# SSD layer: pre-normalising the split input tiles between the two halves of the input projection, with wide matmuls and a rescaled z gate in the second half

A Trainium2 kernel in raw Bass, reviewed for correctness before it was run.

## The reference

~~~python
import math
import jax, jax.numpy as jnp
from jax import lax
import numpy as np
D_MODEL = 2048
BATCH = 1
SEQ = 256
DEPTH = 2
N_MIXERS = 2
N_LAYERS_A = (DEPTH + 1) // 2
N_LAYERS_B = DEPTH // 2
NORM_EPS = 1e-6
PLE_DIM = 256
D_FF = -(-8 * D_MODEL // (3 * 256)) * 256
LRU_WIDTH = D_MODEL
LRU_HEADS = 8
LRU_BLOCK = LRU_WIDTH // LRU_HEADS
CONV_WIDTH = 4
LRU_C = 8.0
SSD_EXPAND = 2
SSD_INNER = SSD_EXPAND * D_MODEL
SSD_HEAD_DIM = 64
SSD_HEADS = SSD_INNER // SSD_HEAD_DIM
SSD_GROUPS = 8
SSD_HEADS_PER_GROUP = SSD_HEADS // SSD_GROUPS
SSD_STATE = 128
SSD_CHUNK = 128
SSD_CONV_DIM = SSD_INNER + 2 * SSD_GROUPS * SSD_STATE
SSD_IN_DIM = SSD_INNER + SSD_CONV_DIM + SSD_HEADS
SSD_NORM_GROUP = SSD_INNER // SSD_GROUPS
kernel_name = "hybrid_rglru_ssd_swiglu_ple"
def rmsnorm(x, g):
    xf = x.astype(jnp.float32)
    y = xf * lax.rsqrt(jnp.mean(xf * xf, axis=-1, keepdims=True) + NORM_EPS)
    return (y * g.astype(jnp.float32)).astype(x.dtype)
def causal_dwconv(x, w, b):
    W = w.shape[0]
    S = x.shape[1]
    xp = jnp.pad(x, ((0, 0), (W - 1, 0), (0, 0)))
    y = b + xp[:, 0:S] * w[0]
    for k in range(1, W):
        y = y + xp[:, k:k + S] * w[k]
    return y
def _lin_combine(c1, c2):
    a1, b1 = c1
    a2, b2 = c2
    return (a1 * a2, a2 * b1 + b2)
def rglru_mixer(u, w_in, conv_w, conv_b, w_gate_r, b_gate_r, w_gate_i, b_gate_i, lam, w_out):
    bsz, S, _ = u.shape
    xy = u @ w_in
    xr, yg = jnp.split(xy, 2, axis=-1)
    yg = jax.nn.gelu(yg, approximate=True)
    xr = causal_dwconv(xr, conv_w, conv_b)
    xb = xr.reshape(bsz, S, LRU_HEADS, LRU_BLOCK)
    r = jax.nn.sigmoid(jnp.einsum('bshi,hij->bshj', xb, w_gate_r) + b_gate_r).reshape(bsz, S, LRU_WIDTH)
    i = jax.nn.sigmoid(jnp.einsum('bshi,hij->bshj', xb, w_gate_i) + b_gate_i).reshape(bsz, S, LRU_WIDTH)
    log_a = -LRU_C * r.astype(jnp.float32) * jax.nn.softplus(-lam.astype(jnp.float32))
    a = jnp.exp(log_a)
    mult = jnp.sqrt(-jnp.expm1(2.0 * log_a))
    bterm = mult * (i * xr).astype(jnp.float32)
    _, hs = lax.associative_scan(_lin_combine, (a, bterm), axis=1)
    y = hs.astype(u.dtype) * yg
    return y @ w_out
def segsum(x):
    T = x.shape[-1]
    cs = jnp.cumsum(x, axis=-1)
    diff = cs[..., :, None] - cs[..., None, :]
    mask = jnp.tril(jnp.ones((T, T), dtype=bool))
    return jnp.where(mask, diff, -jnp.inf)
def ssd_scan(x, dt, A, Bm, Cm):
    b, S, H, P = x.shape
    L = SSD_CHUNK
    nc = S // L
    G, E, N = SSD_GROUPS, SSD_HEADS_PER_GROUP, SSD_STATE
    X = (x * dt[..., None]).reshape(b, nc, L, G, E, P)
    Adt = (A * dt).reshape(b, nc, L, G, E).transpose(0, 3, 4, 1, 2)
    Bc = Bm.reshape(b, nc, L, G, N)
    Cc = Cm.reshape(b, nc, L, G, N)
    A_cs = jnp.cumsum(Adt, axis=-1)
    Lmat = jnp.exp(segsum(Adt))
    CB = jnp.einsum('bclgn,bcsgn->bgcls', Cc, Bc)
    scores = CB[:, :, None] * Lmat
    y_diag = jnp.einsum('bgecls,bcsgep->bclgep', scores, X)
    decay_states = jnp.exp(A_cs[..., -1:] - A_cs)
    states = jnp.einsum('bclgn,bgecl,bclgep->bcgepn', Bc, decay_states, X)
    states = jnp.concatenate([jnp.zeros_like(states[:, :1]), states], axis=1)
    chunk_tot = jnp.pad(A_cs[..., -1], ((0, 0), (0, 0), (0, 0), (1, 0)))
    decay_chunk = jnp.exp(segsum(chunk_tot))
    states_in = jnp.einsum('bgezc,bcgepn->bzgepn', decay_chunk, states)[:, :-1]
    y_off = jnp.einsum('bclgn,bcgepn,bgecl->bclgep', Cc, states_in, jnp.exp(A_cs))
    return (y_diag + y_off).reshape(b, S, H, P)
def ssd_mixer(u, w_in, conv_w, conv_b, dt_bias, a_log, d_skip, norm_g, w_out):
    b, S, _ = u.shape
    G, N = SSD_GROUPS, SSD_STATE
    zxbcdt = u @ w_in
    z = zxbcdt[..., :SSD_INNER]
    xbc = zxbcdt[..., SSD_INNER:SSD_INNER + SSD_CONV_DIM]
    dt = zxbcdt[..., SSD_INNER + SSD_CONV_DIM:]
    xbc = jax.nn.silu(causal_dwconv(xbc, conv_w, conv_b))
    xs = xbc[..., :SSD_INNER].reshape(b, S, SSD_HEADS, SSD_HEAD_DIM).astype(jnp.float32)
    Bm = xbc[..., SSD_INNER:SSD_INNER + G * N].reshape(b, S, G, N).astype(jnp.float32)
    Cm = xbc[..., SSD_INNER + G * N:].reshape(b, S, G, N).astype(jnp.float32)
    dt = jax.nn.softplus(dt.astype(jnp.float32) + dt_bias.astype(jnp.float32))
    A = -jnp.exp(a_log.astype(jnp.float32))
    y = ssd_scan(xs, dt, A, Bm, Cm)
    y = y + d_skip.astype(jnp.float32)[:, None] * xs
    y = y.reshape(b, S, SSD_INNER) * jax.nn.silu(z.astype(jnp.float32))
    yg = y.reshape(b, S, SSD_GROUPS, SSD_NORM_GROUP)
    yg = yg * lax.rsqrt(jnp.mean(yg * yg, axis=-1, keepdims=True) + NORM_EPS)
    y = (yg.reshape(b, S, SSD_INNER) * norm_g.astype(jnp.float32)).astype(u.dtype)
    return y @ w_out
def swiglu(u, w_gate, w_up, w_down):
    return (jax.nn.silu(u @ w_gate) * (u @ w_up)) @ w_down
def setup_inputs(seed: int = 0) -> dict:
    key = jax.random.key(seed)
    ks = jax.random.split(key, 32)
    f32 = jnp.float32
    nrm = lambda k, shape, scale: jax.random.normal(k, shape, f32) * scale
    gain = lambda k, shape: 1.0 + 0.02 * jax.random.normal(k, shape, f32)
    x = jax.random.normal(ks[0], (BATCH, SEQ, D_MODEL), f32)
    p = jax.random.normal(ks[1], (DEPTH, BATCH, SEQ, PLE_DIM), f32)
    norm_mix_g = gain(ks[2], (DEPTH, D_MODEL))
    norm_ffn_g = gain(ks[3], (DEPTH, D_MODEL))
    norm_ple_g = gain(ks[4], (DEPTH, D_MODEL))
    final_norm_g = gain(ks[5], (D_MODEL,))
    a_w_in = nrm(ks[6], (N_LAYERS_A, D_MODEL, 2 * LRU_WIDTH), D_MODEL ** -0.5)
    a_conv_w = nrm(ks[7], (N_LAYERS_A, CONV_WIDTH, LRU_WIDTH), CONV_WIDTH ** -0.5)
    a_conv_b = nrm(ks[8], (N_LAYERS_A, LRU_WIDTH), 0.01)
    a_w_gate_r = nrm(ks[9], (N_LAYERS_A, LRU_HEADS, LRU_BLOCK, LRU_BLOCK), LRU_BLOCK ** -0.5)
    a_b_gate_r = nrm(ks[10], (N_LAYERS_A, LRU_HEADS, LRU_BLOCK), 0.01)
    a_w_gate_i = nrm(ks[11], (N_LAYERS_A, LRU_HEADS, LRU_BLOCK, LRU_BLOCK), LRU_BLOCK ** -0.5)
    a_b_gate_i = nrm(ks[12], (N_LAYERS_A, LRU_HEADS, LRU_BLOCK), 0.01)
    u_a = jax.random.uniform(ks[13], (N_LAYERS_A, LRU_WIDTH), f32, 0.9, 0.999)
    s_a = u_a ** (1.0 / LRU_C)
    a_lambda = jnp.log(s_a) - jnp.log1p(-s_a)
    a_w_out = nrm(ks[14], (N_LAYERS_A, LRU_WIDTH, D_MODEL), LRU_WIDTH ** -0.5)
    b_w_in = nrm(ks[15], (N_LAYERS_B, D_MODEL, SSD_IN_DIM), D_MODEL ** -0.5)
    b_conv_w = nrm(ks[16], (N_LAYERS_B, CONV_WIDTH, SSD_CONV_DIM), CONV_WIDTH ** -0.5)
    b_conv_b = nrm(ks[17], (N_LAYERS_B, SSD_CONV_DIM), 0.01)
    dt0 = jnp.exp(jax.random.uniform(ks[18], (N_LAYERS_B, SSD_HEADS), f32, math.log(1e-3), math.log(1e-1)))
    b_dt_bias = dt0 + jnp.log(-jnp.expm1(-dt0))
    b_a_log = jnp.log(jax.random.uniform(ks[19], (N_LAYERS_B, SSD_HEADS), f32, 1.0, 16.0))
    b_d_skip = 1.0 + 0.1 * jax.random.normal(ks[20], (N_LAYERS_B, SSD_HEADS), f32)
    b_norm_g = gain(ks[21], (N_LAYERS_B, SSD_INNER))
    b_w_out = nrm(ks[22], (N_LAYERS_B, SSD_INNER, D_MODEL), SSD_INNER ** -0.5)
    ffn_w_gate = nrm(ks[23], (DEPTH, D_MODEL, D_FF), D_MODEL ** -0.5)
    ffn_w_up = nrm(ks[24], (DEPTH, D_MODEL, D_FF), D_MODEL ** -0.5)
    ffn_w_down = nrm(ks[25], (DEPTH, D_FF, D_MODEL), D_FF ** -0.5)
    ple_w_proj = nrm(ks[26], (DEPTH, PLE_DIM, D_MODEL), PLE_DIM ** -0.5)
    ple_w_gate = nrm(ks[27], (DEPTH, D_MODEL, D_MODEL), D_MODEL ** -0.5)
    return {"x": x, "p": p, "norm_mix_g": norm_mix_g, "norm_ffn_g": norm_ffn_g,
            "norm_ple_g": norm_ple_g, "final_norm_g": final_norm_g,
            "a_w_in": a_w_in, "a_conv_w": a_conv_w, "a_conv_b": a_conv_b,
            "a_w_gate_r": a_w_gate_r, "a_b_gate_r": a_b_gate_r,
            "a_w_gate_i": a_w_gate_i, "a_b_gate_i": a_b_gate_i,
            "a_lambda": a_lambda, "a_w_out": a_w_out,
            "b_w_in": b_w_in, "b_conv_w": b_conv_w, "b_conv_b": b_conv_b,
            "b_dt_bias": b_dt_bias, "b_a_log": b_a_log, "b_d_skip": b_d_skip,
            "b_norm_g": b_norm_g, "b_w_out": b_w_out,
            "ffn_w_gate": ffn_w_gate, "ffn_w_up": ffn_w_up, "ffn_w_down": ffn_w_down,
            "ple_w_proj": ple_w_proj, "ple_w_gate": ple_w_gate}
def reference(x, p, norm_mix_g, norm_ffn_g, norm_ple_g, final_norm_g,
              a_w_in, a_conv_w, a_conv_b, a_w_gate_r, a_b_gate_r, a_w_gate_i, a_b_gate_i,
              a_lambda, a_w_out,
              b_w_in, b_conv_w, b_conv_b, b_dt_bias, b_a_log, b_d_skip, b_norm_g, b_w_out,
              ffn_w_gate, ffn_w_up, ffn_w_down, ple_w_proj, ple_w_gate):
    h = x
    for i in range(DEPTH):
        u = rmsnorm(h, norm_mix_g[i])
        j = i // N_MIXERS
        if i % N_MIXERS == 0:
            m = rglru_mixer(u, a_w_in[j], a_conv_w[j], a_conv_b[j], a_w_gate_r[j], a_b_gate_r[j],
                            a_w_gate_i[j], a_b_gate_i[j], a_lambda[j], a_w_out[j])
        else:
            m = ssd_mixer(u, b_w_in[j], b_conv_w[j], b_conv_b[j], b_dt_bias[j], b_a_log[j],
                          b_d_skip[j], b_norm_g[j], b_w_out[j])
        h = h + m
        h = h + swiglu(rmsnorm(h, norm_ffn_g[i]), ffn_w_gate[i], ffn_w_up[i], ffn_w_down[i])
        gate = jax.nn.sigmoid(rmsnorm(h, norm_ple_g[i]) @ ple_w_gate[i])
        h = h + gate * (p[i].astype(h.dtype) @ ple_w_proj[i])
    return rmsnorm(h, final_norm_g)
_drawn_inputs = setup_inputs
def setup_inputs(seed=0):
    import zlib
    import numpy as np
    out = dict(_drawn_inputs(seed))
    spreads = {}
    factors = {'norm_ffn_g': 3.036,
     'norm_ple_g': 64.0,
     'final_norm_g': 7.532,
     'a_b_gate_r': 40.772,
     'a_b_gate_i': 22.841,
     'b_conv_b': 6.804,
     'b_norm_g': 18.019}
    for name, (base, spread) in spreads.items():
        noise = np.random.default_rng([zlib.crc32(name.encode()), seed]).standard_normal(out[name].shape)
        drawn = base * np.exp(spread * noise) if base else spread * noise
        out[name] = __import__('jax').numpy.asarray(drawn.astype(out[name].dtype))
    for name, factor in factors.items():
        out[name] = (out[name] * factor).astype(out[name].dtype)
    return out
~~~

## The kernel before

This version passed the check below.

Parts that the change does not touch are left out, as marked.

~~~python
from contextlib import ExitStack
import concourse.bass as bass
from concourse import mybir
F32 = mybir.dt.float32
F32R = mybir.dt.float32r
ALU = mybir.AluOpType
ACT = mybir.ActivationFunctionType
P = 128
SEQ = 256
D = 2048
KT = D // P
EPS = 1e-6
ARENA = 11464
FF_TILES = 44
HALF = FF_TILES // 2
LRU_HEADS = 8
GROUPS = 8
HEADS = 64
GROUP_HEADS = HEADS // GROUPS
CHUNK = 128
RING = 4
LEAD = 3
BLOCK = P
PIECE = 8
HEAD_ORDER = (0, 2, 4, 1, 3, 6, 5, 7)
HEAD_DONE = (4, 5, 7, 8)
WARM = 12
LAST_HEAD = {0: (0, 1), 1: (2, 3), 2: (4,), 3: (5,), 4: (6,), 5: (7,)}
WIDE = ("A2", "F1", "F2", "B2")
LAST = ((0, 4), (4, 4), (8, 4), (12, 2), (14, 2))
GELU_C = 0.7978845608028654
GELU_S = 0.044715 ** 0.5
BANKS4 = [2, 3, 0, 1]
PAIRED = {"A2": BANKS4 + [6, 7, 4, 5], "B2": [0, 1, 2, 3, 5, 6, 4, 7]}
GAINS = 7 * KT
A_PAR = 8
B_PAR = 38
# ... lines 38 to 75 left out
def trunk(nc, t, out):
    with ExitStack() as ctx:
        def sb(name, shape, dt=F32):
            return ctx.enter_context(nc.sbuf_tensor(name, shape, dt))
        def sem(name):
            return ctx.enter_context(nc.semaphore(name))
        h = sb("h", [P, KT, SEQ])
        R = [sb(f"R{i}", [P, 2, HALF, SEQ], F32R) for i in range(2)]
# ... lines 84 to 143 left out
        bank = [ctx.enter_context(nc.psum_tensor(f"bank{i}", [P, 512], F32)) for i in range(8)]
        assert used[0] <= ARENA
        cs_dram = nc.dram_tensor("cs_rows", [HEADS, SEQ], F32, kind="Internal").ap()
# ... lines 147 to 149 left out
        p_in = sem("p_in")
        w_landed = [sem(f"w_landed{i}") for i in range(RING)]
        g_landed = sem("g_landed")
        w_hi, w_lo, w_used, bank_free = sem("w_hi"), sem("w_lo"), sem("w_used"), sem("bank_free")
        g_hi, g_lo, g_used = sem("g_hi"), sem("g_lo"), sem("g_used")
        const_done = sem("const_done")
        dve_own, act_own, pool_own = sem("dve_own"), sem("act_own"), sem("pool_own")
        u0_hi, square8_done = sem("u0_hi"), [sem("square8_done0"), sem("square8_done1")]
        uh_done, u_ready = sem("uh_done"), sem("u_ready")
        tile_square = sem("tile_square")
        sumsq2_done = sem("sumsq2_done")
        yz_done = sem("yz_done")
        sumsq_done, stats_done, var_done, rinv_done = sem("sumsq_done"), sem("stats_done"), sem("var_done"), sem("rinv_done")
        tanh_done, mid_done, mid_hi, mid_ready = sem("tanh_done"), sem("mid_done"), sem("mid_hi"), sem("mid_ready")
        p_hi, p_lo = sem("p_hi"), sem("p_lo")
        ple_t, h_done = sem("ple_t"), sem("h_done")
        softexp_in, softexp_out = sem("softexp_in"), sem("softexp_out")
        kk_mid, kk_done, atap_done = sem("kk_mid"), sem("kk_done"), sem("atap_done")
        xc_done, xc_hi, xc_lo = sem("xc_done"), sem("xc_hi"), sem("xc_lo")
# ... lines 169 to 190 left out
        def at(expr, n=1):
            return bass.ds(expr, n)
        def steps(engine, ph, body, chain, per):
            chain.close()
            body(0, True)
# ... lines 196 to 218 left out
        def source(ph):
            name, layer = ph["name"], ph["layer"]
            if name == "A2":
                return 1
            if name == "B2":
                return 0
            if name == "F2":
                return 1 - u_buf[("F1", layer)]
            return u_buf[(name, layer)]
        def sumsq_base(norm):
            return norm * (KT + 1) - KT
        def next_u(norm):
            return {1: 0, 2: 0, 3: 1, 4: 1, 5: 1}[norm]
        gained_h = arena[:, keep:keep + KT * SEQ].rearrange("p (m t) -> p m t", m=KT)
        block = ctx.enter_context(nc.Block())
        @block.sync
        def _(sp):
            def load_x(*parts):
                for c in parts:
                    sp.dma_start(h[:, 4 * c:4 * c + 4, :], t["xT"][:, 4 * c:4 * c + 4, :]).then_inc(x_in[c], 16)
            sp.dma_start(gains[:], t["gains"]).then_inc(gains_in, 16)
            for index, ph in enumerate(phases):
                src, widths, n = t[ph["name"] + str(ph["layer"])], ph["widths"], len(ph["widths"])
                src0 = ph["half"] * (4 if ph["name"] in PAIRED else ph["iters"])
                def body(it, first, ph=ph, src=src, widths=widths, n=n, src0=src0, index=index):
                    at0 = 0
                    for q, w in enumerate(widths):
# ... lines 246 to 303 left out
        def _(pe):
# ... lines 305 to 307 left out
                return nc.tensor.matmul(dst, lo_w, hi_x, start=False, stop=last)
            def piece(ph, it, q, blocks):
                p = it * len(ph["widths"]) + ph["piece0"] + q
                pe.wait_ge(w_lo, p + 1)
                for b, (before, dst, src, k, first, last) in enumerate(blocks):
                    for s, v in before:
                        pe.wait_ge(s, v)
                    cols = slice(b * BLOCK, (b + 1) * BLOCK)
                    gate = ph["name"] == "PL" and k < KT and not (q > 37 or q == 37 and b > 1)
                    if ph["name"] not in WIDE and not (ph["name"] == "B1" and q >= 12 or gate):
                        mm = three(dst[:, 0:SEQ], whi[:, q % RING, cols], wlo[:, q % RING, cols], src[:, 0, k, :],
                                   src[:, 1, k, :], first, last)
                        continue
                    nc.tensor.matmul(dst.rearrange("p (s t) -> p s t", s=2), whi[:, q % RING, cols], src[:, :, k, :],
                                     start=first, stop=False)
                    mm = nc.tensor.matmul(dst[:, 0:SEQ], wlo[:, q % RING, cols], src[:, 0, k, :], start=False, stop=last)
                mm.then_inc(w_used, 1)
            def free(ph, it, j):
                n = it * ph["groups"] + ph["group0"] + j
# ... lines 327 to 363 left out
            for _ in range(WARM):
                nc.tensor.matmul(bank[7][:, 0:P], ones[:], ones[:], start=True, stop=True)
            mids = 0
            for index, ph in enumerate(phases):
                name, norm = ph["name"], norm_of(ph)
                if name in ("A1", "F1", "PL", "B1"):
                    number = {("A1", 0): 0, ("F1", 0): 1, ("PL", 0): 2, ("B1", 1): 3, ("F1", 1): 4, ("PL", 1): 5}[
                        (name, ph["layer"])]
                    base, tiles, ready = 16 * number, KT, u_ready
                elif name == "A2":
                    base, tiles, ready = 0, KT, y_lo
                elif name == "B2":
                    base, tiles, ready = 16 * ph["half"], KT, yn_lo
                else:
                    base, tiles, ready = mids, HALF, mid_ready
                    mids += HALF
                ahead = {"A1": 1, "A2": KT // 2, "B2": KT // 2}.get(name, tiles - 4)
                def operand_ready(k, base=base, ready=ready, ahead=ahead):
                    if k == 0:
                        return [(ready, base + ahead)]
                    return [(ready, base + k + 1)] if k >= ahead else []
                def decay_products(base=base):
                    pe.wait_ge(g_lo, LRU_HEADS + 2)
                    for k in range(KT):
# ... lines 388 to 393 left out
                def decay_columns():
# ... lines 395 to 401 left out
                    nc.tensor.transpose(bank[5][:, 256:320], dt_dec, ident[0:HEADS, 0:HEADS]).then_inc(col_t, 1)
                def body(it, first, ph=ph, name=name, norm=norm, operand_ready=operand_ready):
                    items = matmul_groups(ph, it, operand_ready)
                    if norm == 0 and first:
# ... lines 406 to 490 left out
        def _(act):
# ... lines 492 to 522 left out
            for index, ph in enumerate(phases):
# ... lines 524 to 534 left out
                def finished(m):
                    layer = ph["layer"]
                    act.wait_ge(h_done, layer * KT + m + 1)
                    if layer == 0:
                        nc.scalar.activation(R[next_u(3)][:, 0, m, :], h[:, m, :], ACT.Copy,
                                             scale=gains[:, 3 * KT + m:3 * KT + m + 1]).then_inc(uh_done, 1)
                    act.wait_ge(sumsq_done, sumsq_base(next_norm(ph)) + m + 1)
                    nc.scalar.activation(square[:], h[:, m, :], ACT.Square).then_inc(tile_square, 1)
                def gate_tanh(m):
                    act.wait_ge(bank_free, gate0 + 2 * m + 1)
                    nc.scalar.activation(swi_t[:, m % 2, :], swi_g[:, m % 2, :], ACT.Tanh).then_inc(ple_t, 1)
                def decay_steps(q):
                    if q == 2:
# ... lines 548 to 552 left out
                def split_dt_weights(part):
                    act.wait_ge(g_landed, 16 * (LRU_HEADS + 1))
                    r, lo = ((1, 0), (0, 1024))[part]
                    nc.scalar.activation(R[r][:, 0, 16:20, :], graw[:, lo:lo + 1024].rearrange("p (k t) -> p k t", k=4),
                                         ACT.Copy).then_inc(g_hi, 1)
                def gates(head):
                    act.wait_ge(g_used, head + 1)
                    for g, dst in ((0, tr), (1, ti)):
                        for j in range(2):
                            nc.scalar.activation(dst[:, j, :], bank[4 + g][:, j * SEQ:(j + 1) * SEQ], ACT.Tanh,
                                                 bias=apar[:, at(head * 2 + j), 5 + g:6 + g].rearrange("p a b -> p (a b)"),
                                                 scale=0.5).then_inc(gate_t, 1)
                def decays(head):
                    act.wait_ge(gate_t, head * 4 + 2)
                    kk = [apar[:, at(head * 2 + j), 7:8].rearrange("p a b -> p (a b)") for j in range(2)]
                    for j in range(2):
                        nc.scalar.activation(av[:, j, :], tr[:, j, :], ACT.Exp, bias=kk[j], scale=kk[j]).then_inc(a_done, 1)
                    for j in range(2):
                        nc.scalar.activation(tr[:, j, :], tr[:, j, :], ACT.Tanh, bias=kk[j], scale=kk[j]).then_inc(e_done, 1)
                    act.wait_ge(a_done, head * 2 + 2)
                    nc.scalar.activation(sq, av, ACT.Square).then_inc(asq_done, 1)
                def gelu_square(head, hh):
                    act.wait_ge(bank_free, head * 4 + 8)
                    nc.scalar.activation(ge, yv[:, hh], ACT.Square, scale=GELU_S).then_inc(square_done, 1)
                def mult(head):
                    act.wait_ge(s_done, head + 1)
                    nc.scalar.activation(sq, sq, ACT.Sqrt, scale=-1.0).then_inc(mult_done, 1)
                def gelu(head, hh):
                    act.wait_ge(gelu_q, head + 1)
                    nc.scalar.activation(ge, ge, ACT.Tanh, scale=GELU_C).then_inc(gelu_t, 1)
                def lru_y(head, hh):
                    act.wait_ge(y_done, head + 1)
                    nc.scalar.activation(R[1][:, 0, at(head * 2, 2), :], yv[:, hh], ACT.Copy).then_inc(y_hi, 1)
                def chain_step(head, hh, s):
                    if s == 0:
# ... lines 588 to 597 left out
                def body(it, first, ph=ph, name=name, n=n, index=index):
                    last = isinstance(it, int) and it == ph["iters"] - 1
                    for q in range(n):
# ... lines 601 to 616 left out
                        if name in PAIRED and next_norm(ph) is not None and q > 8:
                            j = q - 9
                            k, m = next_norm(ph), it * 8 + j
                            act.wait_ge(bank_free, it * 8 + ph["group0"] + 4 + j + 1)
                            nc.scalar.activation(R[next_u(k)][:, 0, m, :], h[:, m, :], ACT.Copy,
                                                 scale=gains[:, k * KT + m:k * KT + m + 1]).then_inc(uh_done, 1)
                        if name == "A2" and first:
                            for s in LAST_HEAD.get(q, ()):
                                chain_step(LRU_HEADS - 1, 1, s)
                        if name == "B2" and first:
                            local = ph["half"] * 4 + 3
                            if q == 0:
                                z_tanh(4, 19, local, phases[index - 1]["group0"])
                            if q == 1:
                                y_square(local)
                            if q == 5:
                                group_rinv(local)
                            if q == 6:
                                group_hi(local, 3)
                        if name == "A1":
                            head, hh, s = it * 2 + q // 8, q // 8, q % 8
                            taps_at = {5: 0, 6: 1} if first and q < 8 else {2: 0, 4: 1}
                            if s in taps_at:
                                j = taps_at[s]
                                act.wait_ge(bank_free, it * 8 + ph["group0"] + 4 + hh * 4 + j + 1)
                                nc.scalar.activation(xc[:, hh, j, :], xpad[:, j, 3:3 + SEQ], ACT.Identity,
                                                     bias=flat(apar[:, at(head * 2 + j), 4:5]),
                                                     scale=flat(apar[:, at(head * 2 + j), 3:4])).then_inc(atap_done, 1)
                            if first and q == 12:
                                decays(0)
                            elif not (first and q < 8) and s != 5:
                                chain_step(head - 1, 1 - hh, {0: 8, 1: 8, 2: 0, 3: 8}.get(s, s) if first else s)
                            if s in ((6, 7) if first and q < 8 else (3, 5)):
                                j = s - 6 if first and q < 8 else s // 5
                                act.wait_ge(xc_done, head * 2 + j + 1)
                                if not (first and q < 8):
                                    act.wait_ge(g_used, head)
                                nc.scalar.activation(R[1][:, 0, 20 + j, :], xc[:, hh, j, :], ACT.Copy).then_inc(xc_hi, 1)
                            if first and q == 13:
                                gelu_square(0, 0)
# ... lines 657 to 669 left out
                        if name == "F1":
                            f = it * 2 + ph["layer"] * FF_TILES + ph["half"] * HALF
                            g = it * 4 + ph["group0"] + 4
                            if q in (2, 6):
                                j = q // 4
                                act.wait_ge(bank_free, g + 2 * j + 1)
                                nc.scalar.activation(swi_t[:, j, :], swi_g[:, j, :], ACT.Tanh).then_inc(tanh_done, 1)
                            if q in (4, 7):
                                j = q // 7
                                act.wait_ge(mid_done, f + j + 1)
                                nc.scalar.activation(R[1 - source(ph)][:, 0, at(it * 2 + j), :].rearrange("p a t -> p (a t)"),
                                                     swi_u[:, j, :], ACT.Copy).then_inc(mid_hi, 1)
                        if name == "PL":
                            if q % 5 == 0 and q:
# ... lines 684 to 692 left out
                        if name == "B1":
# ... lines 694 to 703 left out
                            if q % 2 == 0 and 2 <= q <= 12:
                                nt = q // 2 - 1
                                if nt == 0 and not very_first:
                                    act.wait_ge(y_read, group * 4)
                                act.wait_ge(bank_free, it * ph["groups"] + ph["group0"] + 4 + nt + 1)
                                nc.scalar.activation(ca[:, nt, :], cpad[:, nt % 2, 3:3 + SEQ], ACT.Identity,
                                                     bias=flat(bpar[:, at(group), nt * 5 + 4:nt * 5 + 5]),
                                                     scale=flat(bpar[:, at(group), nt * 5 + 3:nt * 5 + 4])
                                                     ).then_inc(tap_done, 1)
                            if q % 2 == 0 and 4 <= q <= 12 or q == 13:
                                nt = (q + 1) // 2 - 2
                                act.wait_ge(conv_done, group * 6 + nt + 1)
                                nc.scalar.activation(cth[:, nt % 2, :], ca[:, nt, :], ACT.Tanh).then_inc(conv_t, 1)
                            if q == 2 and not first:
                                y_square(group - 1)
# ... lines 719 to 728 left out
                                        r = nc.scalar.activation(csb[:, e, c * CHUNK:(c + 1) * CHUNK],
                                                                 csb[:, e, min(c, 1) * CHUNK:(min(c, 1) + 1) * CHUNK], ACT.Relu,
                                                                 bias=cst[:, c, at(group * GROUP_HEADS + e)], scale=-1.0)
                                own.link(r)
                                nc.scalar.activation(csb[:, e0:e0 + 2, :], csb[:, e0:e0 + 2, :], ACT.Exp, scale=-1.0
                                                     ).then_inc(exp_done, 1)
                def z_tanh(it, q, group, group0=ph["group0"]):
                    j = q // 2 - 6
                    act.wait_ge(bank_free, (it - (j == 3)) * 10 + group0 + 4 + q // 2 + 1)
                    nc.scalar.activation(cth[:, j % 2, :], zt[:, j, :], ACT.Tanh).then_inc(z_t, 1)
                def y_square(group):
                    act.wait_ge(yz_done, group * 4 + 4)
                    nc.scalar.activation(ysq, zt, ACT.Square).then_inc(ysq_done, 1)
                def group_rinv(group):
                    act.wait_ge(gvar_done, group + 1)
                    nc.scalar.activation(grms[:], grms[:], ACT.Sqrt).then_inc(grinv_done, 1)
                def group_hi(group, local):
                    local = local * 4
                    for j in range(4):
# ... lines 748 to 754 left out
        def _(dve):
            own = Chain(dve, dve_own)
            V = nc.vector
            def lo(p, q, w):
                slot = q % RING
                dve.wait_ge(w_hi, p + 1)
                V.tensor_tensor(wlo[:, slot, 0:w * BLOCK], wraw[:, slot, 0:w * BLOCK],
                                whi[:, slot, 0:w * BLOCK].bitcast(F32), ALU.subtract).then_inc(w_lo, 1)
            def softplus_head(x, e_in):
                own.link(V.tensor_scalar(e_in, x, -1.0, None, ALU.mult))
# ... lines 765 to 797 left out
            def norm(k):
                dve.wait_ge(stats_done, k + 1)
                own.link(V.tensor_scalar(rinvh[:], bank[6][:, 0:SEQ], 1.0 / D, EPS, ALU.mult, ALU.add))
                V.reciprocal(rinvh[:], rinvh[:]).then_inc(var_done, 1)
                dve.wait_ge(rinv_done, k + 1)
                if k in (0, 6):
# ... lines 804 to 830 left out
            def x_low(head, hh, j):
                dve.wait_ge(xc_hi, head * 2 + j + 1)
                V.tensor_tensor(R[1][:, 1, 20 + j, :], xc[:, hh, j, :], R[1][:, 0, 20 + j, :].bitcast(F32),
                                ALU.subtract).then_inc(xc_lo, 1)
            def gates_low(head):
                dve.wait_ge(g_hi, head + 1)
                V.tensor_tensor(R[1][:, 1, 16:20, :], graw[:, 0:1024].rearrange("p (k t) -> p k t", k=4),
                                R[1][:, 0, 16:20, :].bitcast(F32), ALU.subtract).then_inc(g_lo, 1)
            def y_low(head, hh):
                dve.wait_ge(y_hi, head + 1)
                for j in range(2):
                    V.tensor_tensor(R[1][:, 1, at(head * 2 + j), :].rearrange("p a t -> p (a t)"), yv[:, hh, j, :],
                                    R[1][:, 0, at(head * 2 + j), :].rearrange("p a t -> p (a t)").bitcast(F32),
                                    ALU.subtract).then_inc(y_lo, 1)
            def fold_squares():
                dve.wait_ge(square8_done[1], 1)
# ... lines 847 to 855 left out
            for index, ph in enumerate(phases):
                name, n = ph["name"], len(ph["widths"])
                def split_p_low():
                    src = R[u_buf[("PL", ph["layer"])]]
                    dve.wait_ge(p_hi, ph["layer"] + 1)
                    V.tensor_tensor(src[:, 1, 20:22, :], praw.rearrange("p (k t) -> p k t", k=2),
                                    src[:, 0, 20:22, :].bitcast(F32), ALU.subtract).then_inc(p_lo, 1)
                def gated_tile(m, p):
                    g0, j = ph["group0"] + 4, m % 2
                    done = m + ph["layer"] * KT + 1
                    dve.wait_ge(w_used, p + 1)
                    dve.wait_ge(ple_t, done)
                    V.scalar_tensor_tensor(out=swi_g[:, j, :], in0=swi_t[:, j, :], scalar=1.0,
                                           in1=bank[BANKS4[2 * j + 1]][:, 0:SEQ], op0=ALU.add, op1=ALU.mult
                                           ).then_inc(bank_free, 1)
                    dve.wait_ge(bank_free, g0 + 2 * m + 2)
                    V.scalar_tensor_tensor(out=h[:, m, :], in0=swi_g[:, j, :], scalar=0.5, in1=h[:, m, :],
                                           op0=ALU.mult, op1=ALU.add).then_inc(h_done, 1)
# ... lines 874 to 881 left out
                def split_dt_weights(part):
                    dve.wait_ge(g_hi, LRU_HEADS + 1 + part)
                    r, at0 = ((1, 0), (0, 1024))[part]
                    V.tensor_tensor(R[r][:, 1, 16:20, :], graw[:, at0:at0 + 1024].rearrange("p (k t) -> p k t", k=4),
                                    R[r][:, 0, 16:20, :].bitcast(F32), ALU.subtract).then_inc(g_lo, 1)
                def decay_steps(q):
                    if q == 2:
# ... lines 889 to 908 left out
                    elif q == 10:
                        dve.wait_ge(col_t, 1)
                        V.tensor_copy(cst[:, 0:2, :], bank[5][:, 0:128].rearrange("p (c e) -> p c e", c=2)).then_inc(col_done, 1)
                        V.tensor_copy(cst[:, 2, :], bank[5][:, 256:320]).then_inc(col_done, 1)
                        own.link(V.tensor_copy(dtt, bank[5][:, 128:256].rearrange("p (c e) -> p c e", c=2)))
                def flat(x):
                    return x.rearrange("p a t -> p (a t)")
                def fold(number, dst):
                    own.link(V.tensor_reduce(dst, bank[number][:].rearrange("p (s t) -> p t s", s=2), mybir.AxisListType.X, ALU.add))
                def conv(pad, dst, taps, bias, count, done):
                    own.link(V.tensor_scalar(dst, pad[:, 3:3 + SEQ], taps(3), bias, ALU.mult, ALU.add))
                    later_taps(pad, dst, taps, done)
                def later_taps(pad, dst, taps, done):
                    for k in (2, 1):
                        own.link(V.scalar_tensor_tensor(out=dst, in0=pad[:, k:k + SEQ], scalar=taps(k), in1=dst,
                                                        op0=ALU.mult, op1=ALU.add))
                    V.scalar_tensor_tensor(out=dst, in0=pad[:, 0:SEQ], scalar=taps(0), in1=dst, op0=ALU.mult,
                                           op1=ALU.add).then_inc(done, 1)
                def chain_step(head, hh, s):
# ... lines 928 to 952 left out
                def body(it, first, ph=ph, name=name, n=n, index=index):
                    last = isinstance(it, int) and it == ph["iters"] - 1
                    for q in range(n):
# ... lines 956 to 982 left out
                        if name == "A1":
# ... lines 984 to 1000 left out
                            for j in ended:
                                if j > 1:
                                    continue
                                dve.wait_ge(w_used, ended_at(j))
                                V.tensor_tensor(xpad[:, j, 3:3 + SEQ], bank[BANKS4[j]][:, 0:SEQ], rinv[:], ALU.mult
                                                ).then_inc(bank_free, 1)
                            taps_at = {5: 0, 6: 1} if first and q < 8 else {2: 0, 4: 1}
                            if s in taps_at:
# ... lines 1009 to 1013 left out
                            for j in ended:
                                if j < 2:
                                    continue
                                dve.wait_ge(w_used, ended_at(j))
                                if j == 2 and not first:
                                    dve.wait_ge(y_lo, head * 2 - 2)
                                V.tensor_tensor(yv[:, hh, j - 2, :], bank[BANKS4[j]][:, 0:SEQ], rinv[:], ALU.mult
                                                ).then_inc(bank_free, 1)
                            if first and q == 7:
                                kk_fraction()
                            if first and q == 8:
                                split_first_gates()
                        if name in ("A2", "F2", "B2"):
                            per = n // 4
                            if q % per == per - 1 if name == "F2" else q >= 8:
                                j = q // per if name == "F2" else q - 8
                                m = it * ph["groups"] + j
                                dve.wait_ge(w_used, p + 1)
                                row = flat(h[:, at(m), :])
                                src = bank[PAIRED[name][j] if name in PAIRED else BANKS4[j]]
                                own.link(V.tensor_tensor(row, src[:, 0:SEQ], row, ALU.add))
                                V.tensor_tensor(row, src[:, SEQ:2 * SEQ], row, ALU.add).then_inc(bank_free, 1)
                                if next_norm(ph) is not None:
                                    k = next_norm(ph)
                                    if name in PAIRED and j > 0:
                                        u_low(k, m - 1, m + (k - 1) * KT, next_u(k))
                                    if name not in PAIRED or j == 7:
                                        dve.wait_ge(bank_free, g0 + j + 1)
                                        u_split(k, m, m + (k - 1) * KT + 1, next_u(k))
                        if name == "F1":
                            f = it * 2 + ph["layer"] * FF_TILES + ph["half"] * HALF
                            j = q // 4
                            if q in (1, 5):
                                dve.wait_ge(w_used, p + 1)
                                fold(BANKS4[2 * j], swi_g[:, j, :])
                                V.tensor_tensor(swi_g[:, j, :], swi_g[:, j, :], rinvh[:], ALU.mult).then_inc(bank_free, 1)
                            if q in (3, 7):
                                dve.wait_ge(tanh_done, f + j + 1)
                                own.mark(V.scalar_tensor_tensor(out=swi_g[:, j, :], in0=swi_t[:, j, :], scalar=1.0,
                                                                in1=swi_g[:, j, :], op0=ALU.add, op1=ALU.mult))
                            if q in (3, 7):
                                dve.wait_ge(w_used, p + 1)
                                if not (first and ph["layer"] == 0 and ph["half"] == 0):
                                    dve.wait_ge(mid_ready, f + j - 1)
                                fold(BANKS4[2 * j + 1], swi_u[:, j, :])
                                V.tensor_tensor(swi_u[:, j, :], swi_u[:, j, :], rinv[:], ALU.mult).then_inc(bank_free, 1)
                                dve.wait_ge(bank_free, g0 + 2 * j + 2)
                                own.need(own.latest())
                                V.tensor_tensor(swi_u[:, j, :], swi_g[:, j, :], swi_u[:, j, :], ALU.mult
                                                ).then_inc(mid_done, 1)
                        if name == "PL":
                            if q % 5 == 0 and q:
                                gated_tile(q // 5 * 2 - 1, p - 1)
                            if q % 5 in (1, 4):
                                j = q % 5 // 4
                                dve.wait_ge(w_used, p + 1)
                                src = bank[BANKS4[2 * j]][:, 0:SEQ]
                                if q < n - 1:
                                    fold(BANKS4[2 * j], swi_g[:, j, :])
                                    src = swi_g[:, j, :]
                                V.tensor_tensor(swi_g[:, j, :], src, rinvh[:], ALU.mult).then_inc(bank_free, 1)
                            if q % 5 == 2:
                                gated_tile(q // 5 * 2, p)
# ... lines 1077 to 1081 left out
                        if name == "B1":
# ... lines 1083 to 1093 left out
                            if q % 2 == 0 and 2 <= q <= 12:
                                nt = q // 2 - 1
                                dve.wait_ge(tap_done, group * 6 + nt + 1)
                                later_taps(cpad[:, nt % 2], ca[:, nt, :],
                                           lambda k, nt=nt, group=group: flat(bpar[:, at(group), nt * 5 + k:nt * 5 + k + 1]),
                                           conv_done)
                            if q % 2 == 0 and 4 <= q <= 12 or q == 13:
                                nt = (q + 1) // 2 - 2
                                dve.wait_ge(conv_t, group * 6 + nt + 1)
                                V.scalar_tensor_tensor(out=ca[:, nt, :], in0=cth[:, nt % 2, :], scalar=1.0,
                                                       in1=ca[:, nt, :], op0=ALU.add, op1=ALU.mult).then_inc(silu_done, 1)
                            if q % 2 == 1:
                                dve.wait_ge(w_used, p + 1)
                                src = bank[BANKS4[q // 2 % 4]][:, 0:SEQ]
                            if q % 2 == 1 and q < 12:
                                nt = q // 2
                                V.tensor_tensor(cpad[:, nt % 2, 3:3 + SEQ], src, rinv[:], ALU.mult).then_inc(bank_free, 1)
                            if q % 2 == 1 and q > 12:
                                j = q // 2 - 6
                                if j == 0 and not very_first:
                                    dve.wait_ge(yn_lo, group * 4)
                                fold(BANKS4[q // 2 % 4], zt[:, j, :])
                                V.tensor_tensor(zt[:, j, :], zt[:, j, :], rinvh[:], ALU.mult).then_inc(bank_free, 1)
                            if q in (14, 16, 18):
                                z_silu(group, q // 2 - 7)
                            if q == 14:
                                dve.wait_ge(turned, group + 1)
                                own.mark(V.tensor_tensor(cbm[:, 0:2, :], bank[4][:, 0:256].rearrange("p (c l) -> p c l", c=2),
                                                         causal[:].rearrange("p (c l) -> p c l", c=1)
                                                         .broadcast_to([P, 2, CHUNK]), ALU.mult))
                                own.mark(V.tensor_copy(cbm[:, 2, :], bank[4][:, 256:384]))
                                def by_head(x):
# ... lines 1126 to 1132 left out
                                                         ALU.mult))
                            if q in (15, 17):
                                h0 = 0 if q == 15 else 4
                                dve.wait_ge(exp_done, group * 4 + h0 // 2 + 2)
                                if q == 15:
                                    own.need(own.latest())
                                V.tensor_tensor(csb[:, h0:h0 + 4, :], csb[:, h0:h0 + 4, :],
                                                cbm.rearrange("p c l -> p (c l)").rearrange("p (e n) -> p e n", e=1)
                                                .broadcast_to([P, 4, 3 * CHUNK]), ALU.mult).then_inc(sc_done, 1)
                def z_silu(group, j):
                    dve.wait_ge(z_t, group * 4 + j + 1)
                    own.mark(V.scalar_tensor_tensor(out=zt[:, j, :], in0=cth[:, j % 2, :], scalar=1.0,
                                                    in1=zt[:, j, :], op0=ALU.add, op1=ALU.mult))
                def group_y(group):
                    dsk = lambda j: flat(bpar[:, at(group), 30 + j:31 + j])
                    dve.wait_ge(y_mm, group * 2 + 2)
                    own.need(own.latest())
                    for j in range(4):
                        src = bank[6 if j < 2 else 4][:, (j % 2) * SEQ:(j % 2 + 1) * SEQ]
                        V.scalar_tensor_tensor(out=ca[:, 2 + j, :], in0=ca[:, 2 + j, :], scalar=dsk(j), in1=src,
                                               op0=ALU.mult, op1=ALU.add).then_inc(y_read, 1)
                    dve.wait_ge(y_read, group * 4 + 4)
                    for j in range(4):
                        V.tensor_tensor(zt[:, j, :], ca[:, 2 + j, :], zt[:, j, :], ALU.mult).then_inc(yz_done, 1)
                def group_var(group):
                    dve.wait_ge(gstat_mm, group + 1)
                    own.link(V.tensor_scalar(grms[:], bank[7][:, 0:SEQ], 1.0 / 512, EPS, ALU.mult, ALU.add))
                    V.reciprocal(grms[:], grms[:]).then_inc(gvar_done, 1)
                def group_norm(group):
                    dve.wait_ge(grinv_done, group + 1)
                    for j in range(4):
                        V.scalar_tensor_tensor(out=zt[:, j, :], in0=zt[:, j, :], scalar=flat(bpar[:, at(group), 34 + j:35 + j]),
                                               in1=grms[:], op0=ALU.mult, op1=ALU.mult).then_inc(yn_done, 1)
                steps(dve, ph, body, own, {"A1": 14, "B1": 25, "F1": 6, "PL": 0, "F2": 4}.get(name, 8))
                own.close()
            dve.wait_ge(h_done, 2 * KT)
            V.tensor_tensor(swi_u[:, 0, :], h[:, KT - 1, :], h[:, KT - 1, :], ALU.mult).then_inc(last_square, 1)
            norm(6)
            dve.wait_ge(gained, KT)
            for m, n in LAST:
                V.tensor_tensor(h[:, m:m + n, :], gained_h[:, m:m + n, :],
                                rinv[:].rearrange("p (a t) -> p a t", a=1).broadcast_to([P, n, SEQ]), ALU.mult
                                ).then_inc(out_ready, 1)
        @block.gpsimd
        def _(pool):
            G = nc.gpsimd
# ... lines 1179 to 1331 left out
def kernel(**inputs):
# ... lines 1333 to 1338 left out
    t = {k: nc.dram_tensor(f"in_{k}", v.shape, F32, kind="ExternalInput").ap() for k, v in laid.items()}
    out = nc.dram_tensor("out_hT", (P, KT, SEQ), F32, kind="ExternalOutput").ap()
# ... lines 1341 to 1344 left out
~~~

## The change

The input of the SSD projection is kept as an unnormalised hi/lo split of h times gain, and every projected tile is multiplied by the row factor afterwards. While the first half of the output projection runs, this version folds `rinv` into the sixteen tiles of `R[1]` and splits them again. The second half of the input projection can then use the two-matmul wide form throughout, and a single reduce empties each bank. The z gate loses its factor of one half there, so the tanh takes `scale=0.5` and the group norm uses four times the epsilon.

~~~diff
--- before.py
+++ after.py
@@ -155,8 +155,9 @@
         const_done = sem("const_done")
         dve_own, act_own, pool_own = sem("dve_own"), sem("act_own"), sem("pool_own")
         u0_hi, square8_done = sem("u0_hi"), [sem("square8_done0"), sem("square8_done1")]
         uh_done, u_ready = sem("uh_done"), sem("u_ready")
+        un_mid, un_hi, un_ready = sem("un_mid"), sem("un_hi"), sem("un_ready")
         tile_square = sem("tile_square")
         sumsq2_done = sem("sumsq2_done")
         yz_done = sem("yz_done")
         sumsq_done, stats_done, var_done, rinv_done = sem("sumsq_done"), sem("stats_done"), sem("var_done"), sem("rinv_done")
@@ -224,8 +225,14 @@
                 return 0
             if name == "F2":
                 return 1 - u_buf[("F1", layer)]
             return u_buf[(name, layer)]
+        def renewed(ph, it, q):
+            if ph["name"] != "B2" or ph["half"]:
+                return ()
+            if it == 0:
+                return (q // 2 - 4,) if q >= 8 and q % 2 == 0 else ()
+            return (4 + q,) if q < 8 else (8 + q // 2,) if q % 2 == 0 else ()
         def sumsq_base(norm):
             return norm * (KT + 1) - KT
         def next_u(norm):
             return {1: 0, 2: 0, 3: 1, 4: 1, 5: 1}[norm]
@@ -313,9 +320,9 @@
                     for s, v in before:
                         pe.wait_ge(s, v)
                     cols = slice(b * BLOCK, (b + 1) * BLOCK)
                     gate = ph["name"] == "PL" and k < KT and not (q > 37 or q == 37 and b > 1)
-                    if ph["name"] not in WIDE and not (ph["name"] == "B1" and q >= 12 or gate):
+                    if ph["name"] not in WIDE and not (ph["name"] == "B1" and (q >= 12 or ph["half"]) or gate):
                         mm = three(dst[:, 0:SEQ], whi[:, q % RING, cols], wlo[:, q % RING, cols], src[:, 0, k, :],
                                    src[:, 1, k, :], first, last)
                         continue
                     nc.tensor.matmul(dst.rearrange("p (s t) -> p s t", s=2), whi[:, q % RING, cols], src[:, :, k, :],
@@ -369,8 +376,10 @@
                 if name in ("A1", "F1", "PL", "B1"):
                     number = {("A1", 0): 0, ("F1", 0): 1, ("PL", 0): 2, ("B1", 1): 3, ("F1", 1): 4, ("PL", 1): 5}[
                         (name, ph["layer"])]
                     base, tiles, ready = 16 * number, KT, u_ready
+                    if name == "B1" and ph["half"]:
+                        base, ready = 0, un_ready
                 elif name == "A2":
                     base, tiles, ready = 0, KT, y_lo
                 elif name == "B2":
                     base, tiles, ready = 16 * ph["half"], KT, yn_lo
@@ -622,8 +631,13 @@
                                                  scale=gains[:, k * KT + m:k * KT + m + 1]).then_inc(uh_done, 1)
                         if name == "A2" and first:
                             for s in LAST_HEAD.get(q, ()):
                                 chain_step(LRU_HEADS - 1, 1, s)
+                        for k in renewed(ph, it, q):
+                            if k == 0:
+                                act.wait_ge(w_used, ph["piece0"])
+                            act.wait_ge(un_mid, k + 1)
+                            nc.scalar.activation(R[1][:, 0, k, :], swi_u[:, k % 2, :], ACT.Copy).then_inc(un_hi, 1)
                         if name == "B2" and first:
                             local = ph["half"] * 4 + 3
                             if q == 0:
                                 z_tanh(4, 19, local, phases[index - 1]["group0"])
@@ -734,9 +748,10 @@
                                                      ).then_inc(exp_done, 1)
                 def z_tanh(it, q, group, group0=ph["group0"]):
                     j = q // 2 - 6
                     act.wait_ge(bank_free, (it - (j == 3)) * 10 + group0 + 4 + q // 2 + 1)
-                    nc.scalar.activation(cth[:, j % 2, :], zt[:, j, :], ACT.Tanh).then_inc(z_t, 1)
+                    nc.scalar.activation(cth[:, j % 2, :], zt[:, j, :], ACT.Tanh, scale=0.5 if ph["half"] else 1.0
+                                         ).then_inc(z_t, 1)
                 def y_square(group):
                     act.wait_ge(yz_done, group * 4 + 4)
                     nc.scalar.activation(ysq, zt, ACT.Square).then_inc(ysq_done, 1)
                 def group_rinv(group):
@@ -914,8 +929,11 @@
                 def flat(x):
                     return x.rearrange("p a t -> p (a t)")
                 def fold(number, dst):
                     own.link(V.tensor_reduce(dst, bank[number][:].rearrange("p (s t) -> p t s", s=2), mybir.AxisListType.X, ALU.add))
+                def sum_halves(number, dst):
+                    V.tensor_reduce(dst, bank[number][:].rearrange("p (s t) -> p t s", s=2), mybir.AxisListType.X, ALU.add
+                                    ).then_inc(bank_free, 1)
                 def conv(pad, dst, taps, bias, count, done):
                     own.link(V.tensor_scalar(dst, pad[:, 3:3 + SEQ], taps(3), bias, ALU.mult, ALU.add))
                     later_taps(pad, dst, taps, done)
                 def later_taps(pad, dst, taps, done):
@@ -1039,8 +1057,16 @@
                                         u_low(k, m - 1, m + (k - 1) * KT, next_u(k))
                                     if name not in PAIRED or j == 7:
                                         dve.wait_ge(bank_free, g0 + j + 1)
                                         u_split(k, m, m + (k - 1) * KT + 1, next_u(k))
+                        for k in renewed(ph, it, q):
+                            t_ = swi_u[:, k % 2, :]
+                            own.link(V.tensor_tensor(t_, R[1][:, 0, k, :].bitcast(F32), R[1][:, 1, k, :].bitcast(F32), ALU.add))
+                            V.tensor_tensor(t_, t_, rinv[:], ALU.mult).then_inc(un_mid, 1)
+                            if k:
+                                renewed_low(k - 1)
+                            if k == KT - 1:
+                                renewed_low(k)
                         if name == "F1":
                             f = it * 2 + ph["layer"] * FF_TILES + ph["half"] * HALF
                             j = q // 4
                             if q in (1, 5):
@@ -1106,15 +1132,21 @@
                                 dve.wait_ge(w_used, p + 1)
                                 src = bank[BANKS4[q // 2 % 4]][:, 0:SEQ]
                             if q % 2 == 1 and q < 12:
                                 nt = q // 2
-                                V.tensor_tensor(cpad[:, nt % 2, 3:3 + SEQ], src, rinv[:], ALU.mult).then_inc(bank_free, 1)
+                                if ph["half"]:
+                                    sum_halves(BANKS4[nt % 4], cpad[:, nt % 2, 3:3 + SEQ])
+                                else:
+                                    V.tensor_tensor(cpad[:, nt % 2, 3:3 + SEQ], src, rinv[:], ALU.mult).then_inc(bank_free, 1)
                             if q % 2 == 1 and q > 12:
                                 j = q // 2 - 6
                                 if j == 0 and not very_first:
                                     dve.wait_ge(yn_lo, group * 4)
-                                fold(BANKS4[q // 2 % 4], zt[:, j, :])
-                                V.tensor_tensor(zt[:, j, :], zt[:, j, :], rinvh[:], ALU.mult).then_inc(bank_free, 1)
+                                if ph["half"]:
+                                    sum_halves(BANKS4[q // 2 % 4], zt[:, j, :])
+                                else:
+                                    fold(BANKS4[q // 2 % 4], zt[:, j, :])
+                                    V.tensor_tensor(zt[:, j, :], zt[:, j, :], rinvh[:], ALU.mult).then_inc(bank_free, 1)
                             if q in (14, 16, 18):
                                 z_silu(group, q // 2 - 7)
                             if q == 14:
                                 dve.wait_ge(turned, group + 1)
@@ -1138,8 +1170,12 @@
                                     own.need(own.latest())
                                 V.tensor_tensor(csb[:, h0:h0 + 4, :], csb[:, h0:h0 + 4, :],
                                                 cbm.rearrange("p c l -> p (c l)").rearrange("p (e n) -> p e n", e=1)
                                                 .broadcast_to([P, 4, 3 * CHUNK]), ALU.mult).then_inc(sc_done, 1)
+                def renewed_low(k):
+                    dve.wait_ge(un_hi, k + 1)
+                    V.tensor_tensor(R[1][:, 1, k, :], swi_u[:, k % 2, :], R[1][:, 0, k, :].bitcast(F32), ALU.subtract
+                                    ).then_inc(un_ready, 1)
                 def z_silu(group, j):
                     dve.wait_ge(z_t, group * 4 + j + 1)
                     own.mark(V.scalar_tensor_tensor(out=zt[:, j, :], in0=cth[:, j % 2, :], scalar=1.0,
                                                     in1=zt[:, j, :], op0=ALU.add, op1=ALU.mult))
@@ -1155,16 +1191,17 @@
                     for j in range(4):
                         V.tensor_tensor(zt[:, j, :], ca[:, 2 + j, :], zt[:, j, :], ALU.mult).then_inc(yz_done, 1)
                 def group_var(group):
                     dve.wait_ge(gstat_mm, group + 1)
-                    own.link(V.tensor_scalar(grms[:], bank[7][:, 0:SEQ], 1.0 / 512, EPS, ALU.mult, ALU.add))
+                    eps = EPS * 4 if ph["half"] else EPS
+                    own.link(V.tensor_scalar(grms[:], bank[7][:, 0:SEQ], 1.0 / 512, eps, ALU.mult, ALU.add))
                     V.reciprocal(grms[:], grms[:]).then_inc(gvar_done, 1)
                 def group_norm(group):
                     dve.wait_ge(grinv_done, group + 1)
                     for j in range(4):
                         V.scalar_tensor_tensor(out=zt[:, j, :], in0=zt[:, j, :], scalar=flat(bpar[:, at(group), 34 + j:35 + j]),
                                                in1=grms[:], op0=ALU.mult, op1=ALU.mult).then_inc(yn_done, 1)
-                steps(dve, ph, body, own, {"A1": 14, "B1": 25, "F1": 6, "PL": 0, "F2": 4}.get(name, 8))
+                steps(dve, ph, body, own, {"A1": 14, "B1": 21 if ph["half"] else 25, "B2": 8 if ph["half"] else 20, "F1": 6, "PL": 0, "F2": 4}.get(name, 8))
                 own.close()
             dve.wait_ge(h_done, 2 * KT)
             V.tensor_tensor(swi_u[:, 0, :], h[:, KT - 1, :], h[:, KT - 1, :], ALU.mult).then_inc(last_square, 1)
             norm(6)
~~~

## The check

The check is the build for the chip, then a run in the instruction-level simulator with its race detector on. The run must end, and the outputs must be finite and agree with the reference within bounds. The ways it can end:

A. it passes
B. a data race: two accesses to the same memory (SBUF, PSUM or DRAM) that nothing orders, a PSUM bank conflict among them
C. a semaphore race: a wait that different increments can meet, or an increment or clear that is not ordered with a wait and can change what the wait sees
D. deadlock or hang: instructions wait on each other for ever, whether the build finds the cycle, the simulator stops, or the run times out
E. NaN or inf turns up in an output or on the way
F. wrong values: finite, but they differ from the reference by more than the check allows
G. a read of memory that was never written or still holds another tile's data, or an access out of bounds
H. the build refuses the kernel: no space, an operand or instruction that the hardware rules do not allow, or a check of the builder such as low-precision accumulation
I. the chip stops the program with an error

## The review, before the run

**Coverage of `renewed`.** With `it == 0`, q = 8, 10, 12, 14 give k = 0..3. With `it == 1`, q = 0..7 give 4..11, and q = 8, 10, 12, 14 give 12..15. Each k occurs once and in order, so the constant waits `un_mid >= k+1` and `un_hi >= k+1` fit.
- `it` must be a plain integer in this phase. The PAIRED code already indexes `R[next_u(k)][:, 0, m, :]` and slices `gains` with `m = it * 8 + j` without `at()`, which points to unrolled trips.

**`R[1]` hi and lo.**
- PE reads of the first half end before ACT overwrites: `act.wait_ge(w_used, ph["piece0"])` at k = 0, and ACT runs in order.
- DVE reads both parts in the linked add. The multiply then raises `un_mid`, so ACT's write follows the read.
- The low write waits on `un_hi`, so it inherits the PE ordering.
- PE of the second half waits on `un_ready` from base 0: 12 at k = 0, then k+1 from k = 12. The total reaches 16 through the extra `renewed_low(k)` at `KT - 1`.

**`swi_u`, two slots.**
- The add for k+2 overwrites slot k%2 after `renewed_low(k)`, which waited for ACT's copy.
- For k = 4..11 no semaphore separates `renewed_low(k)` from that add. Both are on DVE, a write after a read in program order. The passing code does the same on ACT: `decays` runs Exp from `tr[:, j, :]`, then Tanh in place on it, with no wait between.
- `renewed_low` reads the product of an earlier DVE multiply. The path `un_mid` → ACT → `un_hi` orders it.

**Deadlock.** In step q, ACT waits for DVE's step-q multiply. DVE in step q needs only the previous `un_hi`, weights prepared ahead, and for q ≥ 8 a PE piece split about three steps earlier. At k = 15 DVE raises `un_mid` before it waits for `un_hi` 16. PE's `un_ready` wait needs only DVE steps of B2, and none of those waits for a piece of the next phase. No cycle.

**Counts.**
- `sum_halves` raises `bank_free` once per tile, as the multiply did.
- DVE chain: B1 loses four `fold` links, 25 − 4 = 21. B2 half 0, trip 1, has 8 row adds plus 12 renewals = 20. Half 1 stays at 8.
- The `own.need(own.latest())` at q = 15 now covers the q = 14 marks, which are the ones it needs.

**Banks.** The wide form fills all 512 columns of banks 0–3. The z tiles of half 0 already do that on the same four banks, under the same `free`/`bank_free` protocol. The TensorE and PSUM pages of the Trainium skill limit an output to one bank, and 512 fp32 columns is exactly one.

**Readers of the reduced tiles.** The `cpad` taps and `z_tanh` wait on `bank_free`, now raised by the reduce. `z_silu` reads `zt` after `z_t`.

**Numerics.**
- In half 1 `zt` holds z rather than z/2. Then tanh(z/2) is correct, and (tanh+1)·z is 2·silu(z).
- The gated y doubles, its mean square is four times larger, and `EPS * 4` keeps the ratio exact.
- The tail of the last group runs in B2 with the same `half`, so scale and epsilon agree. Groups 4..7 never process a group of the other half, because such steps are guarded by `not first`.
- `rinv` still belongs to this norm: the old code used it in half 1 as well.
- Re-splitting hi+lo costs nothing the bounds would notice.

**Least trusted.** The arena layout is not shown. If `swi_u` shares bytes with an SSD buffer that lives across the halves (`cst`, `dtt`, `bpar`) or one prefetched early (`csb`), the scratch writes would corrupt it or race. The end of the kernel uses `swi_u` beside `gained_h`, which spans `keep` to `keep + 4096`. That suggests `swi_u` lies outside the start of the shared region, but it is no proof.

Chances: A 82%, B 5%, C 1%, D 3%, E 1%, F 5%, G 1%, H 2%, I 0%.

Forecast: A

## The result

The version failed with a data race.

~~~text
RaceCondition: Single-core race (core 0)
WRITE(arena) without proper synchronization with prior op READ(arena) which is DVE instruction #1561, but this WRITE is only synchronized with DVE instructions through #1560.
Prior Instruction I-18985 : DVE TensorTensor wait:S[un_hi]>=4 out=[dt.float32r@R1_set+6400:[[11264, 128], [1, 256]]] in=[dt.float32@arena_set+1792:[[11464, 128], [1, 256]], dt.float32@R1_set+768:[[11264, 128], [1, 256]]] op=AluOpType.subtract  update:S[un_ready]++1
Current Instruction I-18988 : DVE TensorTensor out=[dt.float32@arena_set+1792:[[11464, 128], [1, 256]]] in=[dt.float32@R1_set+1280:[[11264, 128], [1, 256]], dt.float32@R1_set+6912:[[11264, 128], [1, 256]]] op=AluOpType.add  update:S[dve_own]++1
~~~

## The repair

A later version passed the same check. Against the failing version:

~~~diff
--- before.py
+++ after.py
@@ -1054,18 +1054,20 @@
                                 if next_norm(ph) is not None:
                                     k = next_norm(ph)
                                     if name in PAIRED and j > 0:
                                         u_low(k, m - 1, m + (k - 1) * KT, next_u(k))
                                     if name not in PAIRED or j == 7:
                                         dve.wait_ge(bank_free, g0 + j + 1)
                                         u_split(k, m, m + (k - 1) * KT + 1, next_u(k))
                         for k in renewed(ph, it, q):
                             t_ = swi_u[:, k % 2, :]
+                            if k > 1:
+                                dve.wait_ge(un_ready, k - 1)
                             own.link(V.tensor_tensor(t_, R[1][:, 0, k, :].bitcast(F32), R[1][:, 1, k, :].bitcast(F32), ALU.add))
                             V.tensor_tensor(t_, t_, rinv[:], ALU.mult).then_inc(un_mid, 1)
                             if k:
                                 renewed_low(k - 1)
                             if k == KT - 1:
                                 renewed_low(k)
                         if name == "F1":
                             f = it * 2 + ph["layer"] * FF_TILES + ph["half"] * HALF
                             j = q // 4
~~~

## Why

**The fault.** Each trip of the new DVE loop first writes the scratch slot `t_ = swi_u[:, k % 2, :]` with the linked add. It then multiplies in place and, for k above 0, calls `renewed_low(k - 1)`. That call reads the other slot, `swi_u[:, (k-1) % 2, :]`. The next trip's add writes slot `(k+1) % 2`, the slot `renewed_low(k - 1)` has just read. For adds 5 to 11 no printed wait makes that write follow that read's completion.

**The two instructions.** A row of `R1` has 2·22·256 = 11264 elements, so the low half starts at 5632.
- The prior instruction writes `R1_set+6400` = 5632 + 768, and 768 = 3·256. With `wait:S[un_hi]>=4` it is `renewed_low(3)`, reading slot 1.
- The current one reads `R1_set+1280` (5·256) and `R1_set+6912` (5632 + 1280). It is the add of k = 5, which writes slot 1.
- Both name `arena_set+1792`.

In trip `it == 1`, k = 4 falls at q = 0 and k = 5 at q = 1. Among the renewal instructions the order is add 4, multiply 4, `renewed_low(3)`, add 5.

**Why no earlier wait covers it.** `renewed_low(3)` signals completion only through `un_ready`, and DVE never waits on that. Its own `un_hi` wait follows multiply 3 and ACT's copy, both before the read. The link on add 5 is an increment made by the writer, so it orders what follows the write.

By code order the instruction just before `renewed_low(3)` is multiply 4. If the tool counts DVE instructions consecutively, "through #1560" stops there, one short of the reader.

**Why k = 5 is the first report.** For k = 2 and 3, and again from k = 12, every step with q ≥ 8 runs a linked row add, `own.link(V.tensor_tensor(row, src[:, 0:SEQ], row, ALU.add))`. For k = 4, the row add at q = 15 of trip 0 comes in between. For k = 5..11 the steps are q = 1..7 of trip 1 and contain no row add. This fits a link that waits for its own instruction; `Chain` itself is not printed.

**The repair.** The whole repair is `if k > 1:` and `dve.wait_ge(un_ready, k - 1)` before the add. Only `renewed_low` raises `un_ready`, once per k in order. So the value k − 1 means that `renewed_low(0)` to `renewed_low(k - 2)` have completed, and k − 2 was the last reader of slot k % 2. At k = 5 the wait is for 4, which is `renewed_low(3)`.

This is a cure: it is a real wait for the reader's completion, and it stands before every add with k above 1, which are the adds that reuse a slot of this loop. It cannot deadlock, because `renewed_low(k - 2)` stands earlier in DVE's own stream. Nothing else changed, so the wide matmuls, the 0.5 tanh scale, `EPS * 4` and the chain counts 21 and 20 had no part in the failure. The passing later version carries them too.

**Not settled.** The wait that brought DVE up to #1560 is not identifiable from the printed lines. It is also not shown why the checker accepts `decays`, where ACT runs Exp from `tr[:, j, :]` and then Tanh in place with no wait between. One visible difference is that Tanh reads the bytes it overwrites, while add 5 does not read slot 1.

## On a chip

Harm on a chip is not shown. The Trainium skill's "VectorE: DVE Perf Modes" says that a following Vector instruction which is not held may start before the earlier one has finished, and it measures stale data only for a read after a write. Here an in-order engine writes after its own read of the same bytes, and whether that write can overtake the read is neither measured on a skill page nor run above.

## The review in hindsight

The review found the reuse that failed: "For k = 4..11 no semaphore separates `renewed_low(k)` from that add. Both are on DVE, a write after a read in program order." It then closed it with "The passing code does the same on ACT". One accepted ACT pair, in which the second instruction also reads what it overwrites, was taken as a rule for any write after a read on one engine. The review cites no DVE code for that step.

Printed DVE code pointed the other way. `y_low` runs on DVE, reads `yv[:, hh, j, :]` and raises `y_lo`. In A1, DVE itself waits `dve.wait_ge(y_lo, head * 2 - 2)` before it writes `yv` again: the same two-slot reuse, guarded by the reader's completion. F1 likewise waits `dve.wait_ge(mid_ready, f + j - 1)` before it refills `swi_u`, although the lines that raise `mid_ready` are not printed.

The review gave B 5% and placed the least trust in the arena layout, while the reported race is `swi_u` against its own reuse and not against another buffer. Its range was also off. In its sentence k numbers the reader, and the readers with no linked row add before the next write are `renewed_low(3)` to `renewed_low(9)`, before adds 5 to 11. The range 4..11 leaves out `renewed_low(3)`, the reported one, and takes in 10 and 11, whose adds 12 and 13 follow linked row adds.

## What to carry to other kernels

When a change adds a rotating scratch slot, find every reader of each slot and the wait that makes the next writer follow that reader's completion, even when both run on the same engine. Program order on VectorE did not satisfy the race detector here. Check the stretches of a loop without other linked work separately, because neighbouring instructions can order the reuse in some trips and leave it bare in others. Before a precedent closes a suspicion, match its engine and its access pattern, and look for places in the same kernel that guard the same reuse.
